# A change to a kernel

A Trainium2 kernel in raw Bass. Each change is traced through the code before it is run; then its result is given, and at the end why.

## The inputs

From the reference program:

~~~python
D_MODEL = 1024
BATCH = 1
SEQ = 512
DEPTH = 2
H_A = 8
HD_A = 64
DILATED_PAIRS = ((128, 1), (512, 4), (2048, 16))
H_B = 8
HD_B = 64
H_C = 8
Q_LORA = 256
KV_LORA = 128
NOPE_C = 64
ROPE_C = 32
V_C = 64
ROPE_THETA = 10000.0
N_BRANCHES = 3
BRANCH_WIDTH = 512
N_BUCKETS = 32
MAX_DISTANCE = 2048
Q_BLOCK = 128
N_GROUPS = 4
EXPERTS_PER_GROUP = 4
N_EXPERTS = 16
TOP_K = 2
D_FF_EXPERT = 256
EPS = 1e-6
IN_SPLIT_SIZES = (3 * H_A * HD_A, 3 * H_B * HD_B, H_B, Q_LORA, KV_LORA, ROPE_C, N_BRANCHES * D_MODEL)
D_IN = 3 * H_A * HD_A + 3 * H_B * HD_B + H_B + Q_LORA + KV_LORA + ROPE_C + N_BRANCHES * D_MODEL
kernel_name = 'hybrid_dilated_fox_mla_hiermoe'
_drawn_inputs = setup_inputs
def setup_inputs(seed: int = 0) -> dict:
    key = jax.random.key(seed)
    ks = jax.random.split(key, 26)
    f32 = jnp.float32
    L = DEPTH
    def dense(k, shape, fan_in):
        return jax.random.normal(k, shape, f32) * fan_in ** -0.5
    def gain(k, shape):
        return 1.0 + 0.05 * jax.random.normal(k, shape, f32)
    x = jax.random.normal(ks[0], (BATCH, SEQ, D_MODEL), f32)
    offset = jax.random.randint(ks[1], (BATCH, 1), 0, 4096, dtype=jnp.int32)
    positions = offset + jnp.arange(SEQ, dtype=jnp.int32)[None, :]
    return {
        'x': x,
        'positions': positions,
        'rel_bias': 0.1 * jax.random.normal(ks[2], (N_BUCKETS, H_A), f32),
        'norm_mix': gain(ks[3], (L, D_MODEL)),
        'w_in': dense(ks[4], (L, D_MODEL, D_IN), D_MODEL),
        'b_forget': 1.0 + 2.0 * jax.random.uniform(ks[5], (L, H_B), f32),
        'gq_a': gain(ks[6], (L, HD_A)),
        'gk_a': gain(ks[7], (L, HD_A)),
        'gq_b': gain(ks[8], (L, HD_B)),
        'gk_b': gain(ks[9], (L, HD_B)),
        'gq_c': gain(ks[10], (L, NOPE_C + ROPE_C)),
        'gk_c': gain(ks[11], (L, NOPE_C + ROPE_C)),
        'norm_cq': gain(ks[12], (L, Q_LORA)),
        'norm_ckv': gain(ks[13], (L, KV_LORA)),
        'w_uq': dense(ks[14], (L, Q_LORA, H_C * (NOPE_C + ROPE_C)), Q_LORA),
        'w_ukv': dense(ks[15], (L, KV_LORA, H_C * (NOPE_C + V_C)), KV_LORA),
        'w_branch': dense(ks[16], (L, N_BRANCHES, BRANCH_WIDTH, D_MODEL), BRANCH_WIDTH),
        'w_out': dense(ks[17], (L, D_MODEL, D_MODEL), D_MODEL),
        'norm_ffn': gain(ks[18], (L, D_MODEL)),
        'w_router_group': dense(ks[19], (L, D_MODEL, N_GROUPS), D_MODEL),
        'b_router_group': 0.01 * jax.random.normal(ks[20], (L, N_GROUPS), f32),
        'w_router_expert': dense(ks[21], (L, D_MODEL, N_EXPERTS), D_MODEL),
        'b_router_expert': 0.01 * jax.random.normal(ks[22], (L, N_EXPERTS), f32),
        'w_expert_gate': dense(ks[23], (L, N_EXPERTS, D_MODEL, D_FF_EXPERT), D_MODEL),
        'w_expert_up': dense(ks[24], (L, N_EXPERTS, D_MODEL, D_FF_EXPERT), D_MODEL),
        'w_expert_down': dense(ks[25], (L, N_EXPERTS, D_FF_EXPERT, D_MODEL), D_FF_EXPERT),
    }
def setup_inputs(seed=0):
    import zlib
    import numpy as np
    out = dict(_drawn_inputs(seed))
    spreads = {}
    factors = {'gq_a': 3.174, 'gk_c': 4.558, 'b_router_group': 2.984, 'b_router_expert': 3.836}
    for name, (base, spread) in spreads.items():
        noise = np.random.default_rng([zlib.crc32(name.encode()), seed]).standard_normal(out[name].shape)
        drawn = base * np.exp(spread * noise) if base else spread * noise
        out[name] = __import__('jax').numpy.asarray(drawn.astype(out[name].dtype))
    for name, factor in factors.items():
        out[name] = (out[name] * factor).astype(out[name].dtype)
    return out
~~~

## The kernel

This version passes the check below. Parts that the changes do not touch are left out, as marked.

~~~python
from contextlib import ExitStack
import math
import numpy as np
import concourse.bass as bass
from concourse import mybir
F32 = mybir.dt.float32
F32R = mybir.dt.float32r
BF16 = mybir.dt.bfloat16
I32 = mybir.dt.int32
ALU = mybir.AluOpType
ACT = mybir.ActivationFunctionType
AX_X = mybir.AxisListType.X
P = 128
D = 1024
SEQ = 512
DEPTH = 2
KD = D // P
NT = SEQ // P
H = 8
HD = 64
BW = H * HD
NOPE, ROPE = 64, 32
QH = NOPE + ROPE
# ... lines 24 to 29 left out
MASKED = -1.0e30
COL_SMALL = 6 * BW
# ... lines 32 to 34 left out
ORDER = [EG * (e % NG) + e // NG for e in range(NE)]
# ... lines 36 to 38 left out
RAW, HL = 4, 3
BIAS_LEN = SEQ + P
def shape_constants():
# ... lines 42 to 50 left out
    scale = math.sqrt(HD)
# ... lines 52 to 56 left out
    mask = np.where(j <= p + SEQ - P, 0.0, MASKED).astype(np.float32)
    sel = np.zeros((3 * 32, H, P), np.float32)
# ... lines 59 to 71 left out
GROUPS = [("qk", 0, KD, BW), ("qk", 1, KD, BW), ("v", 0, KD, BW), ("small", 0, KD, N_SMALL),
# ... lines 73 to 75 left out
for _b in (1, 2):
    for _c in (0, 1):
        GROUPS += [("gate", 2 * _b + _c, KD, 512), ("branch", 2 * _b + _c, 4, 512)]
GROUPS += [("out", 0, KD, 512), ("out", 1, KD, 512)]
PIECES = [(g, k) for g, grp in enumerate(GROUPS) for k in range(grp[2])]
NP_ = len(PIECES)
NORMED = ("qk", "v", "small", "gate")
START = {g: min(s for s, pc in enumerate(PIECES) if pc[0] == g) for g in range(len(GROUPS))}
END = {g: START[g] + GROUPS[g][2] - 1 for g in START}
GID = {(n, i): g for g, (n, i, _, _) in enumerate(GROUPS)}
OUT0 = START[GID["out", 0]]
OUT1 = START[GID["out", 1]]
# ... lines 88 to 108 stand in the diff
POST_LAG = {"qk": 7, "uq": 9, "ukv": 7}
for _j, _p in enumerate(POSTS):
    _e = END[GID[_p]] + POST_LAG[_p[0]] + (3 if _p == ("uq", 1) else 1 if _p == ("ukv", 1) else 0)
    POST_PE.setdefault(_e, []).append((_j, (0, 1)))
    POST_PE.setdefault(_e + (2 if _p[0] == "uq" else 1), []).append((_j, (2, 3)))
def posts_done(j, n):
    return NT * j + n + 1
SMALL_END = END[GID["small", 0]]
C_TR = {SMALL_END + 9: [("cum",)], SMALL_END + 12: [("C", 0)], SMALL_END + 13: [("C", 1)],
        SMALL_END + 14: [("C", 2)]}
# ... lines 119 to 128 stand in the diff
        for key in turns_of(s):
            order[key] = len(order)
    return order
def turns_of(s):
    keys = list(C_TR.get(s, []))
    for j, toks in POST_PE.get(s, []):
        keys += [("Q", j, t) for t in toks]
    return keys
TURN = turn_order()
SOFT = {0: 1.0 / math.sqrt(HD), 1: 1.0 / math.sqrt(HD), 2: 1.0 / math.sqrt(QH)}
def build(nc, t):
    ctx = ExitStack()
    with ctx:
        def sb(name, shape, dt=F32):
            return ctx.enter_context(nc.sbuf_tensor(name, shape, dt))
        def sem(name):
            return ctx.enter_context(nc.semaphore(name))
        bank = [ctx.enter_context(nc.psum_tensor(f"bank{i}", [P, 512], F32)) for i in range(8)]
        acc, sc_bank, turn, o_bank = bank[0:4], bank[4:6], bank[6], bank[7]
        with nc.sbuf_tensor("x_rows", [P, NT, D], F32) as x_rows:
            pass
        oT1 = sb("oT1", [P, 2, 4, SEQ], F32R)
        oT0 = sb("oT0", [P, 2, 4, SEQ], F32R)
# ... lines 152 to 156 left out
        q_c = sb("q_c", [P, H, SEQ])
        bias_a = q_c
        ac = sb("ac", [P, 6144])
        qT_a = ac[:, 0:2048].rearrange("p (c s) -> p c s", c=4)
        kT_a = ac[:, 2048:4096].rearrange("p (c s) -> p c s", c=4)
        v_a = ac[:, 4096:6144].rearrange("p (n c) -> p n c", n=NT)
        kT_c = ac[:, 0:4096].rearrange("p (h s) -> p h s", h=H)
        v_c = v_a
        bqkv = sb("bqkv", [P, 6144])
        qT_b = bqkv[:, 0:2048].rearrange("p (c s) -> p c s", c=4)
        kT_b = bqkv[:, 2048:4096].rearrange("p (c s) -> p c s", c=4)
        v_b = bqkv[:, 4096:6144].rearrange("p (n c) -> p n c", n=NT)
# ... lines 169 to 173 left out
        prob = sb("prob", [P, 2, 512])
        probT = sb("probT", [P, 2, 512])
        cT_kv = sb("cT_kv", [P, 2, 1, SEQ], F32R)
        cT = [oT1[:, :, 0, :], oT1[:, :, 1, :], cT_kv[:, :, 0, :]]
        ident = sb("ident", [P, P])
        tri = gate_t[:, 0, :]
        mask = sb("mask", [P, SEQ])
        sel = sb("sel", [96, H, P], BF16)
        cum = squares[0:96, 0, :]
        cum_b = squares[0:96, 1, 0:SEQ // 2].bitcast(BF16)
        cum_p = sb("cum_p", [96, SEQ], BF16)
# ... lines 185 to 194 left out
        rsh = sb("rsh", [P, NT])
        pw = sb("pw", [P, 32])
        ssq2 = sb("ssq", [P, 2, NT, 8])
# ... lines 198 to 206 stand in the diff
        gcol = sb("gcol", [P, KD])
        ghead = sb("ghead", [P, 6])
# ... lines 209 to 211 left out
        bfg = sb("bfg", [P, H])
# ... lines 213 to 215 left out
        relb = sb("relb", [N_BUCKETS + 1, H])
        r4 = prob[:, 0, 0:128].rearrange("p (q n c) -> p q n c", q=8, n=NT)
        logit_g = prob[:, 0, 176:192].rearrange("p (n c) -> p n c", n=NT)
# ... lines 219 to 294 left out
        pair_in = [[sem(f"pair_in{b}_{j}") for j in range(6)] for b in range(2)]
# ... lines 296 to 300 left out
        ovs = [{n: sem(f"over{l}_{n}") for n in OV} for l in range(DEPTH)]
        S = {n: sem(n) for n in NAMES}
        (gcol_in, gains_in, bias_in, x_again, hi_ready, lo_ready, piece_used, acc_done, acc_read, gate_read, sum_ready,
# ... lines 304 to 309 left out
         hid_turned, hidT_hi, hidT_lo, waits_passed, x_first, x_done, scaled, o_hi, rows_grown,
# ... lines 311 to 319 left out
        for key in sorted(TURN, key=TURN.get):
            if key[0] == "C":
                LO_TURN[key] = len(LO_TURN)
# ... lines 323 to 340 stand in the diff
            "hidT_hi": NE, "hidT_lo": NE, "x_first": NT, "x_done": NT, "rows_grown": 2 * NT,
            "r_ranked": 2, "r_table": 2, "r_homed": 1, "y_zero": 16}
        for i in range(RAW):
            PER_LAYER[f"raw_in{i}"] = 16 * len(range(i, NP_, RAW))
        for b in range(2):
            PER_LAYER[f"xg_in{b}"] = PER_LAYER[f"y_out{b}"] = 16 * NE // 2
            PER_LAYER[f"y_read{b}"] = NE
            for j in range(6):
                PER_LAYER[f"pair_in{b}_{j}"] = (32 if j < 4 else 16) * NE // 2
# ... lines 350 to 352 left out
        def of(s_, value):
            return PER_LAYER[s_.name] * now[0] + value
# ... lines 355 to 388 left out
        def at(ap, layer):
# ... lines 390 to 405 left out
        def multiplied(eng, i):
# ... lines 407 to 409 left out
            return eng.wait_ge(piece_used, of(piece_used, sum(q != END[PIECES[q][0]] for q in range(i + 1))))
# ... lines 411 to 420 left out
        def split_lo(i, width):
            nc.vector.wait_ge(hi_ready, of(hi_ready, i + 1))
            raw_landed(nc.vector, i)
            nc.vector.scalar_tensor_tensor(out=wl[:, i % HL, 0:width], in0=raw[:, i % RAW, 0:width],
                                           scalar=piece_gain(i), in1=wh[:, i % HL, 0:width].bitcast(F32),
                                           op0=ALU.mult, op1=ALU.subtract).then_inc(lo_ready, 1)
# ... lines 427 to 435 left out
        def turned_rows(n, h, part):
            return xT[:, part, 4 * h:4 * h + 4, n * P:(n + 1) * P]
        def turn_hi_of(n, h):
            nc.scalar.wait_ge(wide_done, of(wide_done, 2 * n + h + 1))
            nc.scalar.activation(turned_rows(n, h, 0), turn_bank(n, h)[:].rearrange("p (k s) -> p k s", k=4), ACT.Copy)\
                .then_inc(wide_hi, 1)
        def turn_lo_of(n, h):
            nc.vector.wait_ge(wide_hi, of(wide_hi, 2 * n + h + 1))
            nc.vector.tensor_tensor(turned_rows(n, h, 1), turn_bank(n, h)[:].rearrange("p (k s) -> p k s", k=4),
                                    turned_rows(n, h, 0).bitcast(F32), ALU.subtract).then_inc(wide_lo, 1)
        def tile_parts(half, n):
            ts = slice(n * P, (n + 1) * P)
# ... lines 448 to 453 stand in the diff
        def passes(out, lhs, rhs, start, stop):
            nc.tensor.matmul(out, lhs[0], rhs[0], start=start, stop=False)
# ... lines 456 to 485 left out
        def pair_hi(e, j, par, half):
            pair, landed, count = pair_place(e, j, par, half)
# ... lines 488 to 498 left out
        def pair_lo(e, j, par, half):
            pair, landed, count = pair_place(e, j, par, half)
# ... lines 501 to 537 left out
        def overflow(eng, body, before=None, last=None):
# ... lines 539 to 1173 left out
        def _(sp):
# ... lines 1175 to 1217 left out
            sp.dma_start(mask[:], t["mask"]).then_inc(const_in, 16)
# ... lines 1219 to 1224 left out
            sp.dma_start(bias_dram[:], biasT.unsqueeze(1).broadcast_to([H, 16, BIAS_LEN])).then_inc(bias_out, 16)
            for layer in range(DEPTH):
# ... lines 1227 to 1234 left out
                for i in range(RAW + (2 if layer else 4), NP_):
# ... lines 1236 to 1239 left out
                    if i in X_BACK:
                        n = X_BACK[i]
                        if n == 0:
                            multiplied(sp, END[GID["branch", 3]])
# ... lines 1244 to 1247 left out
                            .then_inc(x_again, 16)
                    load_piece(i)
# ... lines 1250 to 1256 stand in the diff
                        sp.dma_start(rank_of, t["rank_of"]).then_inc(experts_const, 16)
                for e in range(2):
# ... lines 1259 to 1278 left out
        def _(pe):
# ... lines 1280 to 1286 left out
            def left_right_turn(half, n):
                sums_read(pe, GID["out", half], n)
                for k in range(4):
                    kt = 4 * half + k
                    mm = pe.transpose(bank[n if half else 4 + n][:, k * P:(k + 1) * P],
                                      x_rows[:, n, kt * P:(kt + 1) * P], ident[:])
                mm.then_inc(wide_done, 1)
            def router(half, n):
# ... lines 1295 to 1299 left out
                for k in range(4):
                    w = wrs[:, 4 * half + k].rearrange("p a c -> p (a c)")
                    pe.matmul(out, w, hi[:, k, :], start=(half == 0 and k == 0), stop=False)
                    mm = pe.matmul(out, w, lo[:, k, :], start=False, stop=(half == 1 and k == 3))
                if half:
                    mm.then_inc(router_done, 1)
            def logits_turn(n):
                width = 2 * (NG + NE)
                pe.wait_ge(logits_copied, of(logits_copied, n + 1))
                mm = pe.transpose(bank[0][:, n * 64:n * 64 + width], logits_T[:, n * P:(n + 1) * P],
# ... lines 1310 to 1312 left out
            def tiles_turn(layer):
# ... lines 1314 to 1317 left out
                for n_t in range(NT):
# ... lines 1319 to 1322 left out
                    for h in range(2):
                        if n_t == NT - 1:
                            pe.wait_ge(wide_lo, of(wide_lo, h + 1))
                        for k in range(4):
                            kt = 4 * h + k
                            mm = pe.transpose(turn_bank(n_t, h)[:, k * P:(k + 1) * P],
                                              x_rows[:, n_t, kt * P:(kt + 1) * P], ident[:])
                        mm.then_inc(wide_done, 1)
            def wide_turn(kts):
                for kt in kts:
# ... lines 1333 to 1338 left out
                    if kt >= 4:
                        pe.wait_ge(wide_lo, of(wide_lo, KD + kt - 3))
                    for n_t in range(NT):
                        mm = pe.transpose(wide_bank(kt)[:, n_t * P:(n_t + 1) * P],
                                          rows[:, n_t, kt * P:(kt + 1) * P], ident[:])
                    mm.then_inc(wide_done, 1)
            def piece(s, toks):
# ... lines 1346 to 1353 left out
                if k == 0 and toks[0] == 0:
                    if name == "uq":
                        pe.wait_ge(turn_read, of(turn_read, TURN["C", 1] + 1))
                    if name == "ukv":
                        pe.wait_ge(turn_read, of(turn_read, TURN["C", 2] + 1))
                    if name == "branch":
                        pe.wait_ge(o_ready, of(o_ready, NT * (idx // 2 + 1)))
                    if name == "out" and idx == 0:
                        pe.wait_ge(wide_lo, of(wide_lo, KD + KD // 2))
                for n in toks:
# ... lines 1364 to 1370 left out
                    elif name == "branch":
                        o = (oT0, oT1, oT0)[idx // 2]
# ... lines 1373 to 1375 left out
                    mm = passes(acc[n][:, 0:width], lhs, (wh[:, s % HL, 0:width], wl[:, s % HL, 0:width]),
                                k == 0, k == nk - 1)
                    if k == nk - 1:
# ... lines 1379 to 1427 stand in the diff
                    if kind == "scores":
                        scores(n)
                    elif kind == "turn":
                        turn_probs(n)
                    else:
                        weigh(n)
            def other_turn(key):
                n = TURN[key]
                if n:
                    pe.wait_ge(turn_read, of(turn_read, n))
                if key[0] == "cum":
                    pe.wait_ge(fz_dve, of(fz_dve, 6))
                    for n_t in range(NT):
                        mm = pe.matmul(turn[0:96, n_t * P:SEQ], lf96[:, n_t, :], tri[:, 0:SEQ - n_t * P],
                                       start=(n_t == 0), stop=(n_t == NT - 1))
                elif key[0] == "C":
                    c0 = H + key[1] * P
                    pe.wait_ge(c_ready, of(c_ready, 1))
                    for n_t in range(NT):
                        mm = pe.transpose(turn[:, n_t * P:(n_t + 1) * P], small[:, n_t, c0:c0 + P], ident[:])
                else:
                    _, j, n_t = key
                    pe.wait_ge(post_done, of(post_done, posts_done(j, n_t)))
                    for c in range(4):
                        if j < 4:
                            mm = pe.transpose(turn[:, c * P:(c + 1) * P],
                                              head_rows[j % 2][:, n_t, c * P:(c + 1) * P], ident[:])
                        else:
                            mm = pe.transpose(turn[0:QH, c * P:(c + 1) * P],
                                              head_rows[j % 2][:, n_t, c * QH:(c + 1) * QH], ident[:])
                mm.then_inc(turn_done, 1)
            for layer in range(DEPTH):
# ... lines 1460 to 1476 left out
                last = range(NP_ - HL, NP_)
# ... lines 1478 to 1503 left out
        def _(act):
# ... lines 1505 to 1523 left out
            def tile_hi(half, n):
# ... lines 1525 to 1527 left out
                act.activation(tile_parts(half, n)[0], tile_sums(half, n), ACT.Copy).then_inc(wide_hi, 1)
            act.dma_start(ident[:], t["ident"]).then_inc(ident_in, 16)
            for n in range(NT):
                act.dma_start(x_rows[:, n, :], t["x"].rearrange("b (n p) d -> (b n) p d", p=P)[n]).then_inc(last_in[n], 16)
            def bias_rows():
                act.wait_ge(bias_mm, 2)
                half = BIAS_LEN // 2
                for c in range(2):
                    act.activation(biasT[:, c * half:(c + 1) * half], bank[6 + c][0:H, 0:half], ACT.Copy)\
# ... lines 1537 to 1543 left out
            def wide_hi_of(kts):
                for kt in kts:
                    act.wait_ge(wide_done, of(wide_done, KD + kt + 1))
# ... lines 1547 to 1571 stand in the diff
                    act.activation(cum[:], turn[0:96, :], ACT.Copy).then_inc(turn_read, 1)
                elif key[0] == "C":
                    act.wait_ge(sum_ready, of(sum_ready, NT))
                    if now[0]:
                        act.wait_ge(x_moved, 16 * NT * now[0])
                    act.activation(cT[key[1]][:, 0, :], turn[:], ACT.Copy, scale=gc[:, key[1]:key[1] + 1])\
                        .then_inc(turn_hi, 1)
                else:
                    _, j, n_t = key
                    ts = slice(n_t * P, (n_t + 1) * P)
                    if j < 4:
                        dst = (qT_a, kT_a, qT_b, kT_b)[j][:, :, ts]
                        act.activation(dst, turn[:].rearrange("p (c s) -> p c s", c=4), ACT.Copy,
# ... lines 1585 to 1591 stand in the diff
                                       scale=ghead[0:QH, 4 + (j - 4) // 2:5 + (j - 4) // 2]).then_inc(turn_read, 1)
            def squares_of(j):
                width = (512, 4 * QH, 512)[(j - 2) // 2 if j >= 4 else 0]
                for n in range(NT):
                    m = 4 * j + n
                    act.wait_ge(rows_copied, of(rows_copied, m + 1))
# ... lines 1598 to 1601 left out
                    if m == 8:
                        act.wait_ge(cum_split, of(cum_split, 1))
                    act.activation(squares[:, m % 2, 0:width], head_rows[j % 2][:, n, 0:width], ACT.Square)\
# ... lines 1605 to 1611 stand in the diff
                                   ACT.Copy).then_inc(v_copied, 1)
            for layer in range(DEPTH):
                now[0] = layer
# ... lines 1615 to 1621 left out
                for s in range(NP_):
# ... lines 1623 to 1628 left out
                    if s == SMALL_END + 4:
                        act.wait_ge(fz_dve, of(fz_dve, 2))
                        act.activation(fz[:, 2, :], fz[:, 1, :], ACT.Exp, scale=-1.0).then_inc(fz_act, 1)
                        act.wait_ge(fz_act, of(fz_act, 1))
                        act.activation(fz[:, 3, :], fz[:, 2, :], ACT.Ln, bias=1.0).then_inc(fz_act, 1)
# ... lines 1634 to 1640 left out
                    if s == OUT0 + 5:
                        act.wait_ge(wr_split, of(wr_split, 1))
                        act.activation(wrs[:, :, 0, :], wr[:], ACT.Copy).then_inc(wr_split, 1)
                    if s:
                        g = PIECES[s - 1][0]
                        if END[g] == s - 1 and GROUPS[g][0] == "gate":
                            for n in range(NT):
# ... lines 1648 to 1650 left out
                                act.activation(gate_t[:, n, :], acc[n][:], ACT.Tanh, scale=rsh[:, n:n + 1])\
# ... lines 1652 to 1656 left out
                            tile_hi(0, LEFT_TURN[s, n])
                    for key in turns_of(s)[0:1]:
                        turned(key)
# ... lines 1660 to 1672 stand in the diff
                        values_of(VC_AT[s])
                    if s in SQ_AT:
                        squares_of(SQ_AT[s])
                    if s == SMALL_END + 2:
                        act.wait_ge(small_copied, of(small_copied, NT))
                        act.wait_ge(sq_summed, of(sq_summed, 8))
                        for c, (c0, c1) in enumerate(((H, H + Q_LORA), (H + Q_LORA, H + Q_LORA + KV_LORA),
                                                      (H + Q_LORA + KV_LORA, N_SMALL))):
                            for n in range(NT):
# ... lines 1682 to 1684 left out
                                act.activation(squares[:, (m % 4) // 2, 256 * (m % 2):256 * (m % 2) + c1 - c0], small[:, n, c0:c1], ACT.Square,
                                               accum_out=ssc[:, c, n:n + 1]).then_inc(csq_ready, 1)
                def logits_out(n):
                    act.wait_ge(router_done, of(router_done, n + 1))
                    act.activation(logits_T[:, n * P:(n + 1) * P], bank[4 + n][0:2 * (NG + NE), 0:P], ACT.Copy)\
                        .then_inc(logits_copied, 1)
# ... lines 1691 to 1702 left out
        def _(dve):
            nc.vector.memset(relb[:], 1.0).then_inc(set_ready, 1)
            nc.vector.memset(ghead[:], 1.0).then_inc(set_ready, 1)
            def rope_angles():
# ... lines 1707 to 1715 left out
                parts = (6.28125, 0.0019350051879882812, 2 * math.pi - 6.28125 - 0.0019350051879882812)
# ... lines 1717 to 1725 left out
            def tile_lo(half, n):
                dve.wait_ge(wide_hi, of(wide_hi, 2 * KD + 4 * half + n + 1))
                hi, lo = tile_parts(half, n)
                nc.vector.tensor_tensor(lo, tile_sums(half, n), hi.bitcast(F32), ALU.subtract).then_inc(wide_lo, 1)
            def wide_lo_of(kts):
                for kt in kts:
                    dve.wait_ge(wide_hi, of(wide_hi, KD + kt + 1))
# ... lines 1733 to 1762 stand in the diff
                nc.vector.scalar_tensor_tensor(out=cT[k][:, 1, :], in0=turn[:], scalar=gc[:, k:k + 1],
                                               in1=cT[k][:, 0, :].bitcast(F32), op0=ALU.mult,
                                               op1=ALU.subtract).then_inc(turn_read, 1)
            def read_group(g, n):
                name, idx, _, width = GROUPS[g]
                dve.wait_ge(acc_done, of(acc_done, 4 * g + n + 1))
                src = acc[n][:, 0:width]
                if g in POST_AT:
                    j = POST_AT[g]
                    if j >= 2 and n == 0:
                        dve.wait_ge(turn_done, of(turn_done, TURN["Q", j - 2, NT - 1] + 1))
                    if j >= 2 and n == 0 and j - 2 >= 6:
                        dve.wait_ge(v_copied, of(v_copied, 16))
# ... lines 1776 to 1787 left out
                elif name == "branch":
                    b, c = idx // 2, idx % 2
                    cs = slice(512 * c, 512 * (c + 1))
                    if n == 0 and b == 0 and c == 0:
                        dve.wait_ge(turn_done, of(turn_done, TURN["C", 2] + 1))
                        dve.wait_ge(post_done, of(post_done, posts_done(2, NT - 1)))
                    if n == 0 and b == 0 and c == 1:
                        dve.wait_ge(turn_done, of(turn_done, TURN["Q", 6, NT - 1] + 1))
# ... lines 1796 to 1810 left out
            def after_read(g, n):
                name, idx, _, _ = GROUPS[g]
# ... lines 1813 to 1819 left out
            def sums_of(j):
                name = POSTS[j][0]
                ssq = ssq2[:, j % 2]
                for n in range(NT):
                    m = 4 * j + n
                    dve.wait_ge(sq_ready, of(sq_ready, m + 1))
# ... lines 1826 to 1838 left out
            for layer in range(DEPTH):
# ... lines 1840 to 1846 left out
                for s in range(NP_):
# ... lines 1848 to 1854 left out
                            dve.sem_inc(rows_ready, 1)
                    if s in MERGED_TURN:
# ... lines 1857 to 1874 stand in the diff
                        if key in LO_TURN:
                            turned_lo(key)
# ... lines 1877 to 1881 left out
                    if s == OUT0 + 6:
                        dve.wait_ge(wr_split, of(wr_split, 2))
                        nc.vector.tensor_tensor(wrs[:, :, 1, :], wr[:], wrs[:, :, 0, :].bitcast(F32), ALU.subtract)\
# ... lines 1885 to 1894 stand in the diff
                    hf = lambda q: q.rearrange("p (n h) -> p n h", n=NT)
                    if s == SMALL_END + 2:
                        nc.vector.tensor_tensor(hf(z), small[:, :, 0:H],
                                                bfg[:].unsqueeze(1).broadcast_to([P, NT, H]), ALU.add)\
# ... lines 1899 to 1902 left out
                    if s == SMALL_END + 5:
                        dve.wait_ge(fz_act, of(fz_act, 2))
                        nc.vector.scalar_tensor_tensor(out=a, in0=z, scalar=0.0, in1=ln, op0=ALU.min,
                                                       op1=ALU.subtract).then_inc(fz_dve, 1)
# ... lines 1907 to 1909 left out
                        for c in range(3):
                            nc.vector.tensor_copy(lf96[:, :, 32 * c:32 * c + H], hf(a)).then_inc(fz_dve, 1)
                    if s == SMALL_END + 9:
                        dve.wait_ge(turn_read, of(turn_read, TURN["cum",] + 1))
# ... lines 1914 to 1919 left out
                        nc.vector.tensor_copy(cum_p[64:96, :], cum[64:96, :]).then_inc(cum_split, 1)
# ... lines 1921 to 1931 left out
        def _(pool):
            bounds.extend((pool.to_reg(SEQ - 1), pool.to_reg(3 * SEQ - 1)))
            nc.gpsimd.memset(pw[:], -0.5).then_inc(pool_c, 1)
            pool.dma_start(sel[:].rearrange("p h q -> p (h q)"), t["sel"]).then_inc(sel_in, 16)
# ... lines 1936 to 2078 left out
~~~

## The check

Each version is built for the chip and then run in the instruction-level simulator with its race detector on. The run must end, and the outputs must be finite and agree with the reference within bounds. A version can fail by a data race, a semaphore race, a deadlock, NaN or inf, wrong values, a read of memory that it has not written, or a refusal by the build. The simulator fills memory that was never written with NaN and refuses most reads of bytes that still belong to an earlier tile.

## Change 1, to the kernel above

~~~diff
--- before.py
+++ after.py
@@ -88,21 +88,33 @@
 X_BACK = {END[GID["branch", 3]] + RAW + 2 * n: n for n in range(NT)}
 LEFT_TURN = {(OUT1 + 3, 0): 0, (OUT1 + 3, 2): 1, (OUT1 + 4, 0): 2, (OUT1 + 4, 2): 3}
 MERGED_TURN = {OUT0 - 2: range(0, KD // 2), OUT0 + 2: range(KD // 2, KD)}
-PAIRS = [(b, qt, c) for b in range(3) for qt in range(NT) for c in range(H // 2)]
-PAIR_SLOT = []
-_s = END[GID["v", 0]] + 1
-for _b, _qt, _c in PAIRS:
-    PAIR_SLOT.append(_s)
-    _s += 1 if _b == 2 and _qt == 0 else 2
-PAIR_SLOT.append(_s)
+BLOCKS = [[(0, c), (2, c)] for c in range(H // 2)]
+BLOCKS += [[(1, c), (1, c + 1)] for c in range(0, H // 2, 2)]
+BLOCKS += [[(3, c)] for c in range(H // 2)]
+N_VIS = len(BLOCKS)
+OUT_AFTER = {1: 0, 3: 1, 5: 2, N_VIS - 1: 3}
+OUT_OF = [0, 0, 1, 1, 2, 2, 3, 3, 3, 3]
+VISIT_START = [END[GID["v", 0]] + 1, END[GID["v", 1]] + 1, END[GID["branch", 1]] + 1]
+VISITS = [(b, i) for b in range(3) for i in range(N_VIS)]
+def parts_of(v):
+    at, parts = 0, []
+    for qt, c in BLOCKS[VISITS[v][1]]:
+        w = P * (qt + 1)
+        parts.append((qt, c, at, w))
+        at += w
+    assert at == 512
+    return parts
+def first_unit(v):
+    return sum(2 * len(BLOCKS[i]) for _, i in VISITS[:v])
 EVENTS = {}
-for _p, (_b, _qt, _c) in enumerate(PAIRS):
-    _s, _next = PAIR_SLOT[_p], PAIR_SLOT[_p + 1]
-    _turn = (_s, 3) if _next == _s + 1 else (_s + 1, 2)
-    EVENTS.setdefault((_s, 0), []).append(("scores", _p))
-    EVENTS.setdefault(_turn, []).append(("turn", 2 * _p))
-    EVENTS.setdefault(_turn, []).append(("turn", 2 * _p + 1))
-    EVENTS.setdefault((_next, 0), []).append(("weigh", _p))
+O_SLOT = {}
+for _v, (_b, _i) in enumerate(VISITS):
+    _s = VISIT_START[_b] + 3 * _i
+    EVENTS.setdefault((_s, 0), []).append(("scores", _v))
+    EVENTS.setdefault((_s + 2, 0), []).append(("turn", _v))
+    EVENTS.setdefault((_s + 3, 0), []).append(("weigh", _v))
+    if _i in OUT_AFTER:
+        O_SLOT.setdefault(_s + 3, []).append((_b, OUT_AFTER[_i]))
 POSTS = [("qk", 0), ("qk", 1), ("qk", 2), ("qk", 3), ("uq", 0), ("uq", 1), ("ukv", 0), ("ukv", 1)]
 POST_AT = {GID[p]: j for j, p in enumerate(POSTS)}
 POST_PE = {}
@@ -119,10 +131,6 @@
 SQ_AT = {END[GID[p]] + (3 if p in (("uq", 0), ("ukv", 1)) else 2): j for j, p in enumerate(POSTS)}
 SUM_AT = {END[GID[p]] + (3 if p in (("uq", 0), ("ukv", 1)) else 2): j for j, p in enumerate(POSTS)}
 VC_AT = {END[GID["ukv", 0]] + 3: 6, END[GID["ukv", 1]] + 4: 7}
-O_SLOT = {}
-for _p, (_b, _qt, _c) in enumerate(PAIRS):
-    if _c == H // 2 - 1:
-        O_SLOT.setdefault(PAIR_SLOT[_p + 1], []).append((_b, _qt))
 def turn_order():
     order = {}
     for s in range(OUT0):
@@ -198,9 +206,9 @@
         rsq2 = sb("rsq", [P, 2, NT, 8])
         ssc = sb("ssc", [P, 3, NT])
         rsc = sb("rsc", [P, 3, NT])
-        nmax = sb("nmax", [P, 2])
-        den = sb("den", [P, 2])
-        rden = sb("rden", [P, 2])
+        nmax = sb("nmax", [P, 4])
+        den = sb("den", [P, 4])
+        rden = sb("rden", [P, 4])
         rope_t = sb("rope_t", [P, 4, 4 * HALF])
         kr = sb("kr", [P, NT, ROPE])
         fz = sb("fz", [P, 4, NT * H])
@@ -323,18 +331,18 @@
         block = ctx.enter_context(nc.Block())
         N_GAINS = 8 + 4 + 2 + 3 + 2 + 2
         n_gate = sum(grp[0] == "gate" for grp in GROUPS)
-        n_units = 2 * len(PAIRS)
+        n_units = first_unit(len(VISITS))
         PER_LAYER = {
             "gcol_in": 16, "gains_in": 16 * N_GAINS, "bias_in": 16 * H, "x_again": 16 * NT, "hi_ready": NP_,
             "lo_ready": NP_, "piece_used": NP_ - len(GROUPS), "acc_done": NT * len(GROUPS),
             "acc_read": NT * (len(GROUPS) - n_gate), "gate_read": NT * n_gate, "sum_ready": 3 * NT, "scale_ready": 4,
             "rows_ready": NT, "wide_done": 3 * KD, "wide_hi": 3 * KD, "wide_lo": 3 * KD, "turn_done": len(TURN),
             "turn_hi": 3, "turn_read": len(TURN), "scores_done": n_units,
-            "shifted": n_units, "probs_ready": n_units, "pv_done": len(PAIRS), "scaled": n_units, "o_hi": 3 * NT, "probs_turned": n_units,
-            "probT_ready": n_units, "o_ready": 3 * NT, "v_copied": 16, "rows_copied": 32, "sq_ready": 32,
+            "shifted": n_units, "probs_ready": n_units, "pv_done": len(VISITS), "scaled": n_units, "o_hi": 3 * NT, "probs_turned": 2 * len(VISITS),
+            "probT_ready": 2 * len(VISITS), "o_ready": 3 * NT, "v_copied": 16, "rows_copied": 32, "sq_ready": 32,
             "sq_summed": 32, "post_done": posts_done(7, NT - 1), "branch_ready": 4 * 5, "merged": 16, "cum_split": 1,
             "small_copied": NT, "fz_dve": 6, "fz_act": 2, "csq_ready": 3 * NT, "csum_ready": 1, "c_ready": 1,
-            "dve_own": len(PAIRS), "router_done": NT + 1, "logits_copied": NT, "r_act": 2, "r_mask": 1, "r_counted": 2, "r_addr": 2, "r_ctl": 1,
+            "dve_own": len(VISITS), "router_done": NT + 1, "logits_copied": NT, "r_act": 2, "r_mask": 1, "r_counted": 2, "r_addr": 2, "r_ctl": 1,
             "wr_split": 3, "r_pair": 1, "experts_const": 48, "xn_out": 16 * NT, "pair_hi_ready": 6 * NE,
             "pair_lo_ready": 6 * NE, "pair_used": 3 * NE, "h_done": NE, "y_done": 2 * NE, "xg_turned": 2 * NE,
             "xgT_hi": 2 * NE, "xgT_lo": 2 * NE, "th_ready": NE, "hid_ready": NE, "hid_turned": NE,
@@ -448,6 +456,16 @@
             return [(xT[:, a, 4:KD, ts] if half else oT0[:, a, :, ts]) for a in range(2)]
         def tile_sums(half, n):
             return bank[n if half else 4 + n][:].rearrange("p (k s) -> p k s", k=4)
+        def head_block(b, e, part):
+            o = (oT0, oT1, oT0)[b][:, part]
+            if e < 2:
+                return o[:, 2 * e:2 * e + 2, :].rearrange("p c (a t q) -> p c a t q", t=2, q=P)[:, :, :, 0, :]
+            qt = (1, 3)[e - 2]
+            return o[:, :, qt * P:(qt + 1) * P]
+        def head_sums(e):
+            if e < 2:
+                return o_bank[:].rearrange("p (c a q) -> p c a q", c=2, a=2)
+            return o_bank[:].rearrange("p (c s) -> p c s", c=4)
         def keep_warm(spare, n):
             for _ in range(n):
                 nc.tensor.transpose(spare[:, 0:P], ident[:], ident[:])
@@ -1250,7 +1268,7 @@
                     if i == START[GID["gate", 2]]:
                         sp.dma_start(ytok[0:SEQ], t["zeros"].broadcast_to([SEQ, D])).then_inc(y_zero, 16)
                     if i == OUT0:
-                        sp.wait_ge(pv_done, of(pv_done, len(PAIRS)))
+                        sp.wait_ge(pv_done, of(pv_done, len(VISITS)))
                         sp.dma_start(grow, t["norm_ffn"][layer:layer + 1, :].broadcast_to([P, D]))\
                             .then_inc(experts_const, 16)
                         sp.dma_start(tri2, t["tri"][:, 0:2 * P]).then_inc(experts_const, 16)
@@ -1379,49 +1397,55 @@
                         mm.then_inc(acc_done, 1)
                 if toks[-1] == NT - 1 and k < nk - 1:
                     mm.then_inc(piece_used, 1)
-            def scores(p):
-                b, qt, c = PAIRS[p]
-                w = P * (qt + 1)
-                qs = slice(qt * P, (qt + 1) * P)
-                out = [sc_bank[h][:, 0:w] for h in range(2)]
-                if p:
-                    pe.wait_ge(probT_ready, of(probT_ready, 2 * p))
-                if (qt, c) == (0, 0):
+            def scores(v):
+                b, i = VISITS[v]
+                if v:
+                    pe.wait_ge(probT_ready, of(probT_ready, 2 * v))
+                if i == 0:
                     pe.wait_ge(turn_read, of(turn_read, TURN["Q", (1, 3, 7)[b], NT - 1] + 1))
                     if b == 1:
                         pe.wait_ge(sel_in, 16)
                         pe.wait_ge(cum_split, of(cum_split, 1))
                 if b == 1:
                     for h in range(2):
-                        pe.matmul(out[h], sel[:, 2 * c + h, :], cum_p[:, 0:w], start=True, stop=False)
+                        for qt, c, col, w in parts_of(v):
+                            pe.matmul(sc_bank[h][:, col:col + w], sel[:, 2 * c + h, :], cum_p[:, 0:w],
+                                      start=(col == 0), stop=False)
+                for qt, c, col, w in parts_of(v):
+                    qs = slice(qt * P, (qt + 1) * P)
+                    for h in range(2):
+                        out = sc_bank[h][:, col:col + w]
+                        if b < 2:
+                            q, k = (qT_a, kT_a) if b == 0 else (qT_b, kT_b)
+                            r = slice(h * HD, (h + 1) * HD)
+                            pe.matmul(out, q[r, c, qs], k[r, c, 0:w], start=(b == 0), stop=True)\
+                                .then_inc(scores_done, 1)
+                        else:
+                            pe.matmul(out, q_c[0:QH, 2 * c + h, qs], kT_c[0:QH, 2 * c + h, 0:w], start=True, stop=True)\
+                                .then_inc(scores_done, 1)
+            def turn_probs(v):
+                per = 2 * len(parts_of(v))
                 for h in range(2):
-                    if b < 2:
-                        q, k = (qT_a, kT_a) if b == 0 else (qT_b, kT_b)
-                        r = slice(h * HD, (h + 1) * HD)
-                        pe.matmul(out[h], q[r, c, qs], k[r, c, 0:w], start=(b == 0), stop=True).then_inc(scores_done, 1)
-                    else:
-                        pe.matmul(out[h], q_c[0:QH, 2 * c + h, qs], kT_c[0:QH, 2 * c + h, 0:w], start=True, stop=True)\
-                            .then_inc(scores_done, 1)
-            def turn_probs(u):
-                qt = PAIRS[u // 2][1]
-                pe.wait_ge(scaled, of(scaled, u + 1))
-                for kt in range(qt + 1):
-                    mm = pe.transpose(sc_bank[u % 2][:, kt * P:(kt + 1) * P],
-                                      prob[:, u % 2, kt * P:(kt + 1) * P], ident[:])
-                mm.then_inc(probs_turned, 1)
-            def weigh(p):
-                b, qt, c = PAIRS[p]
-                v = (v_a, v_b, v_c)[b]
-                if (qt, c) == (0, 0):
+                    pe.wait_ge(scaled, of(scaled, first_unit(v) + per - 1 + h))
+                    for kt in range(NT):
+                        mm = pe.transpose(sc_bank[h][:, kt * P:(kt + 1) * P], prob[:, h, kt * P:(kt + 1) * P], ident[:])
+                    mm.then_inc(probs_turned, 1)
+            def weigh(v):
+                b, i = VISITS[v]
+                val = (v_a, v_b, v_c)[b]
+                if i == 0:
                     pe.wait_ge(v_copied, of(v_copied, (4, 8, 16)[b]))
-                if c == 0 and p:
-                    pe.wait_ge(o_ready, of(o_ready, p // 4))
-                pe.wait_ge(probT_ready, of(probT_ready, 2 * p + 2))
-                for kt in range(qt + 1):
-                    for h in range(2):
-                        col = (2 * c + h) * HD
-                        mm = pe.matmul(o_bank[h * HD:(h + 1) * HD, c * P:(c + 1) * P], v[:, kt, col:col + HD],
-                                       probT[:, h, kt * P:(kt + 1) * P], start=(kt == 0), stop=(kt == qt))
+                if v and i in (0, 2, 4, 6):
+                    pe.wait_ge(o_ready, of(o_ready, NT * b + OUT_OF[i]))
+                pe.wait_ge(probT_ready, of(probT_ready, 2 * v + 2))
+                for j, (qt, c, col, w) in enumerate(parts_of(v)):
+                    block = c if qt == 3 else 2 * (i % 2) + j
+                    for kt in range(qt + 1):
+                        for h in range(2):
+                            vc = (2 * c + h) * HD
+                            mm = pe.matmul(o_bank[h * HD:(h + 1) * HD, block * P:(block + 1) * P],
+                                           val[:, kt, vc:vc + HD], probT[:, h, col + kt * P:col + (kt + 1) * P],
+                                           start=(kt == 0), stop=(kt == qt))
                 mm.then_inc(pv_done, 1)
             def attend(s, pos):
                 for kind, n in EVENTS.get((s, pos), []):
@@ -1547,25 +1571,26 @@
                     if kt == 0:
                         multiplied(act, END[GID["gate", 5]])
                     act.activation(xT[:, 0, kt, :], wide_bank(kt)[:], ACT.Copy, scale=0.5).then_inc(wide_hi, 1)
-            def expo(u):
-                w = P * (PAIRS[u // 2][1] + 1)
-                act.wait_ge(shifted, of(shifted, u + 1))
-                act.activation(prob[:, u % 2, 0:w], prob[:, u % 2, 0:w], ACT.Exp, scale=-1.0,
-                               bias=nmax[:, u % 2:u % 2 + 1],
-                               accum_out=den[:, u % 2:u % 2 + 1]).then_inc(probs_ready, 1)
-            def probs_turn(u):
-                w = P * (PAIRS[u // 2][1] + 1)
-                act.wait_ge(probs_turned, of(probs_turned, u + 1))
-                act.activation(probT[:, u % 2, 0:w], sc_bank[u % 2][:, 0:w], ACT.Copy).then_inc(probT_ready, 1)
-            def heads_hi(b, qt):
-                o = (oT0, oT1, oT0)[b]
-                act.wait_ge(pv_done, of(pv_done, 4 * (NT * b + qt + 1)))
-                if b == 2 and qt == 0:
+            def expo(v):
+                u = first_unit(v)
+                for j, (_, _, col, w) in enumerate(parts_of(v)):
+                    for h in range(2):
+                        m = 2 * j + h
+                        act.wait_ge(shifted, of(shifted, u + m + 1))
+                        act.activation(prob[:, h, col:col + w], prob[:, h, col:col + w], ACT.Exp, scale=-1.0,
+                                       bias=nmax[:, m:m + 1], accum_out=den[:, m:m + 1]).then_inc(probs_ready, 1)
+            def probs_turn(v):
+                for h in range(2):
+                    act.wait_ge(probs_turned, of(probs_turned, 2 * v + h + 1))
+                    act.activation(probT[:, h, :], sc_bank[h][:], ACT.Copy).then_inc(probT_ready, 1)
+            def heads_hi(b, e):
+                last = [i for i in OUT_AFTER if OUT_AFTER[i] == e][0]
+                act.wait_ge(pv_done, of(pv_done, N_VIS * b + last + 1))
+                if b == 2 and e == 0:
                     multiplied(act, END[GID["branch", 1]])
-                if b == 1 and qt == 0:
+                if b == 1 and e == 0:
                     multiplied(act, END[GID["uq", 1]])
-                act.activation(o[:, 0, :, qt * P:(qt + 1) * P],
-                               o_bank[:].rearrange("p (c s) -> p c s", c=4), ACT.Copy).then_inc(o_hi, 1)
+                act.activation(head_block(b, e, 0), head_sums(e), ACT.Copy).then_inc(o_hi, 1)
             def turned(key):
                 act.wait_ge(turn_done, of(turn_done, TURN[key] + 1))
                 if key[0] == "cum":
@@ -1585,7 +1610,7 @@
                                        scale=ghead[:, j:j + 1]).then_inc(turn_read, 1)
                     else:
                         if n_t == 0:
-                            act.wait_ge(pv_done, of(pv_done, 4 * NT))
+                            act.wait_ge(pv_done, of(pv_done, N_VIS))
                         full = q_c if j < 6 else kT_c
                         dst = full[0:QH, 4 * (j % 2):4 * (j % 2) + 4, ts]
                         act.activation(dst, turn[0:QH, :].rearrange("p (c s) -> p c s", c=4), ACT.Copy,
@@ -1605,7 +1630,7 @@
                         .then_inc(sq_ready, 1)
             def values_of(j):
                 if j == 6:
-                    act.wait_ge(pv_done, of(pv_done, 4 * NT))
+                    act.wait_ge(pv_done, of(pv_done, N_VIS))
                 for n in range(NT):
                     act.activation(v_c[:, n, 256 * (j - 6):256 * (j - 5)].rearrange("p (h c) -> p h c", h=4),
                                    head_rows[j % 2][:, n, :].rearrange("p (h c) -> p h c", h=4)[:, :, NOPE:],
@@ -1660,13 +1685,12 @@
                     for pos in range(NT):
                         for kind, n in EVENTS.get((s, pos), []):
                             if kind == "scores":
-                                expo(2 * n)
-                                expo(2 * n + 1)
+                                expo(n)
                             elif kind == "turn":
                                 probs_turn(n)
                         if pos == 0:
-                            for b, qt in O_SLOT.get(s, []):
-                                heads_hi(b, qt)
+                            for b, e in O_SLOT.get(s, []):
+                                heads_hi(b, e)
                     for key in turns_of(s)[1:]:
                         turned(key)
                     if s in VC_AT:
@@ -1733,30 +1757,30 @@
                     hi = xT[:, 0, kt, :].bitcast(F32)
                     nc.vector.scalar_tensor_tensor(out=xT[:, 1, kt, :], in0=wide_bank(kt)[:], scalar=0.5, in1=hi,
                                                    op0=ALU.mult, op1=ALU.subtract).then_inc(wide_lo, 1)
-            def shift(u):
-                b, qt, c = PAIRS[u // 2]
-                h = 2 * c + u % 2
-                w = P * (qt + 1)
+            def shift(v, m):
+                b, _ = VISITS[v]
+                qt, c, col, w = parts_of(v)[m // 2]
+                h, u = m % 2, first_unit(v) + m
                 dve.wait_ge(scores_done, of(scores_done, u + 1))
                 if u == 0:
                     dve.wait_ge(bias_in, of(bias_in, 16 * H))
-                add = bias_a[:, h, SEQ - w:] if b == 0 else mask[:, SEQ - w:]
-                nc.vector.tensor_tensor_reduce(prob[:, u % 2, 0:w], sc_bank[u % 2][:, 0:w], add, -SOFT[b], 3.0e38,
-                                               ALU.add, ALU.min, nmax[:, u % 2:u % 2 + 1]).then_inc(shifted, 1)
-            def scale(p):
-                w = P * (PAIRS[p][1] + 1)
-                dve.wait_ge(probs_ready, of(probs_ready, 2 * p + 2))
-                nc.vector.reciprocal(rden[:], den[:]).then_inc(dve_own, 1)
-                dve.wait_ge(dve_own, of(dve_own, p + 1))
-                for h in range(2):
-                    nc.vector.tensor_scalar(prob[:, h, 0:w], prob[:, h, 0:w], rden[:, h:h + 1], None, ALU.mult)\
-                        .then_inc(scaled, 1)
-            def heads_lo(b, qt):
-                o = (oT0, oT1, oT0)[b]
-                qs = slice(qt * P, (qt + 1) * P)
-                dve.wait_ge(o_hi, of(o_hi, NT * b + qt + 1))
-                nc.vector.tensor_tensor(o[:, 1, :, qs], o_bank[:].rearrange("p (c s) -> p c s", c=4),
-                                        o[:, 0, :, qs].bitcast(F32), ALU.subtract).then_inc(o_ready, 1)
+                add = bias_a[:, 2 * c + h, SEQ - w:] if b == 0 else mask[:, SEQ - w:]
+                nc.vector.tensor_tensor_reduce(prob[:, h, col:col + w], sc_bank[h][:, col:col + w], add, -SOFT[b], 3.0e38,
+                                               ALU.add, ALU.min, nmax[:, m:m + 1]).then_inc(shifted, 1)
+            def scale(v):
+                parts, u = parts_of(v), first_unit(v)
+                n_m = 2 * len(parts)
+                dve.wait_ge(probs_ready, of(probs_ready, u + n_m))
+                nc.vector.reciprocal(rden[:, 0:n_m], den[:, 0:n_m]).then_inc(dve_own, 1)
+                dve.wait_ge(dve_own, of(dve_own, v + 1))
+                for m in range(n_m):
+                    _, _, col, w = parts[m // 2]
+                    nc.vector.tensor_scalar(prob[:, m % 2, col:col + w], prob[:, m % 2, col:col + w], rden[:, m:m + 1],
+                                            None, ALU.mult).then_inc(scaled, 1)
+            def heads_lo(b, e):
+                dve.wait_ge(o_hi, of(o_hi, NT * b + e + 1))
+                nc.vector.tensor_tensor(head_block(b, e, 1), head_sums(e), head_block(b, e, 0).bitcast(F32),
+                                        ALU.subtract).then_inc(o_ready, 1)
             def turned_lo(key):
                 dve.wait_ge(turn_hi, of(turn_hi, LO_TURN[key] + 1))
                 k = key[1]
@@ -1857,18 +1881,22 @@
                         wide_lo_of(MERGED_TURN[s])
                     g = PIECES[s - 1][0] if s else None
                     ended = s and s != OUT0 and END[g] == s - 1 and GROUPS[g][0] != "gate"
-                    pair = [n for pos in range(NT) for kind, n in EVENTS.get((s, pos), []) if kind == "scores"]
+                    visit = [n for pos in range(NT) for kind, n in EVENTS.get((s, pos), []) if kind == "scores"]
                     if ended:
                         read_group(g, 0)
                         read_group(g, 1)
-                    for p in pair:
-                        shift(2 * p)
+                    for v in visit:
+                        shift(v, 0)
                     if ended:
                         read_group(g, 2)
-                    for p in pair:
-                        shift(2 * p + 1)
+                    for v in visit:
+                        shift(v, 1)
                     if ended:
                         read_group(g, 3)
+                    for v in visit:
+                        for m in range(2, 2 * len(parts_of(v))):
+                            shift(v, m)
+                    if ended:
                         for n in range(NT):
                             after_read(g, n)
                     for key in turns_of(s):
@@ -1885,10 +1913,10 @@
                             .then_inc(wr_split, 1)
                     if s == OUT1 + 2:
                         route_constants(dve)
-                    for p in pair:
-                        scale(p)
-                    for b, qt in O_SLOT.get(s, []):
-                        heads_lo(b, qt)
+                    for v in visit:
+                        scale(v)
+                    for b, e in O_SLOT.get(s, []):
+                        heads_lo(b, e)
                     if s in SUM_AT:
                         sums_of(SUM_AT[s])
                     z, a, ln = fz[:, 0, :], fz[:, 1, :], fz[:, 3, :]
~~~

### Trace

1. Hunks in order.
- Schedule: `PAIRS` becomes 30 `VISITS` per layer, each filling 512 columns; new `EVENTS`, `O_SLOT`, `VISIT_START`.
- Old `O_SLOT` removed.
- `nmax`, `den`, `rden` grow to [P, 4].
- `PER_LAYER` counts for `pv_done`, `probs_turned`, `probT_ready`, `dve_own`, `n_units`.
- `head_block`, `head_sums`: new views of `oT0`/`oT1` and `o_bank`.
- SP wait on `pv_done` becomes 30.
- PE `scores`, `turn_probs`, `weigh`: two parts share each `sc_bank[h]` (banks 4, 5).
- ACT `expo`, `probs_turn`, `heads_hi`; two `pv_done` waits become `N_VIS`; loop calls.
- DVE `shift`, `scale`, `heads_lo`; loop calls.

2. Parts and counts. Visits 0-3 have (qt 0, col 0, w 128) and (qt 2, col 128, w 384). Visits 4-5 have two of w 256. Visits 6-9 have one of w 512. All sum to 512, so the assert holds. Units per branch: 6·4 + 4·2 = 32, total 96, equal to the old 2·48. `scores_done`, `shifted`, `probs_ready` and `scaled` each get one increment per (part, h), which matches. `probs_turned` and `probT_ready` get 2 per visit = 60; `pv_done` and `dve_own` get 30; `o_hi` and `o_ready` get 4 per branch = 12 = `3 * NT`. The per-layer constants agree.

3. `scores`, visit 0 (b = 0), in PE issue order:
- M1: `sc_bank[0][:, 0:128]`, `scores_done` → 1
- M2: `sc_bank[1][:, 0:128]`, → 2
- M3: `sc_bank[0][:, 128:512]`, → 3
- M4: `sc_bank[1][:, 128:512]`, → 4

No `pe.wait_ge` stands inside the loop `for qt, c, col, w in parts_of(v)`. On DVE, `shift(0, 0)` runs `dve.wait_ge(scores_done, of(scores_done, u + 1))` with u = 0, so it waits for 1, then reads `sc_bank[0][:, 0:128]` on 128 partitions.

Is that read ordered against M3, which writes the same bank? The read waits for M1 only. M3 waits for nothing from DVE: the only PE waits in `scores` are `probT_ready` (the previous visit), `turn_read`, `sel_in` and `cum_split`, all before M1. The columns are disjoint (0:128 against 128:512), but bank 4 and all four quadrants are common. The Trainium skill, "PSUM — Partial Sum Buffer", states that two engines on the same bank and quadrant at once collide even at different addresses, and that PSUM is to be guarded by bank, not by address. In the old code each bank took one final matmul per pair, and that matmul's increment released the reader. Now a PE write to the bank follows the releasing increment with no edge to the reader. This is an unordered PE write and DVE read on one bank.

4. Same question for bank 5. `shift(0, 1)` waits for `scores_done` ≥ 2 and reads `sc_bank[1][:, 0:128]`, while M4 writes `sc_bank[1][:, 128:512]` and increments to 4. Nothing joins them either. The pattern recurs for visits i = 0..5 of every branch: at v = 14 (b = 1, i = 4) `first_unit` = 32 + 16 = 48, `shift(14, 0)` waits for 49, and the write to `sc_bank[0][:, 256:512]` gives 51. For v = 0 the extra `bias_in` wait can delay the read in time, but it is a DMA count and does not order it after M3. Whether `read_group(g, 0)` ahead of it waits on a later PE count depends on the position of `attend` in the PE loop, whose lines are left out. Slots without an ended group have no such wait in the printed lines. Visits 6-9 have one write per bank and are clean.

5. Written-bits in `sc_bank`. For b = 0 and b = 2 each matmul has `start=True`; M3 clears the bits of bank 4 but leaves M1's data, and nothing accumulates. For b = 1: the `sel` matmul at col 0 has `start=True` and clears the bank, the one at col 128 or 256 finds clear bits and overwrites, and the q·k matmuls with `start=False` add onto set bits. By the written bits alone the values are right.

6. `turn_probs(v)`: wait `scaled` ≥ `first_unit + per - 1 + h`. For v = 0, per = 4: h = 0 waits for 3 (m = 0, 1, 2 done, both h = 0 parts scaled), h = 1 waits for 4. For v = 6 (first_unit 24, per 2): 25 and 26. The chain `scores_done` → `shifted` → `probs_ready` ≥ u + n_m → `scaled` puts all shifts of both banks before the transposes. `probs_turn` waits 2v + h + 1 and reads bank h, while the PE writes the other bank. The next `scores` waits `probT_ready` ≥ 2v. Closed by those waits.

7. Reuse of `prob`, `probT`, `den`. `shift` of visit v+1 writes `prob` after `scores_done`, which follows `probT_ready` of v, which follows the transposes that read `prob`. `probT` is rewritten after `probs_turned` of v+1; the PE issues `weigh(v)` at slot s+3 ahead of `scores(v+1)` (appended first to the same `EVENTS` key), and the Trainium skill, "TensorE: Matmul & The Clock Gate", states matmuls finish in program order. `reciprocal` reads `den[:, 0:n_m]` only, all written by `expo` of that visit.

8. `weigh` and `o_bank`. i = 0 writes blocks 0, 1 as (qt 0, c 0), (qt 2, c 0); i = 1 writes blocks 2, 3. `head_sums(0)` is (c, a, q); `head_block(b, 0, ·)` takes c 0:2 and columns a·256 + q, which are qt 0 and qt 2. These match. i = 4, 5 give blocks 0..3 = c 0..3 at qt 1; i = 6..9 give block c at qt 3. Within the partitions of one h (its own quadrants), each group finishes before the next `start=True`. The wait `o_ready` ≥ 4b + `OUT_OF[i]`: v = 2 waits 1, v = 10 waits 4, v = 26 waits 11, each the preceding `heads_lo`. `heads_hi(0, 0)` waits `pv_done` ≥ 2, and `heads_hi(2, 3)` waits 30.

9. Slots and deadlock. A branch spans 31 slots. Branch 0 starts at 24 (8 + 8 + 8 pieces) and its last weigh is at 54. `VISIT_START[1]` and `[2]` depend on `GROUPS` lines 73 to 75, which are left out. If two branches overlapped in slots so far that `scores` came ahead of the earlier branch's last turn, it would wait for `probT_ready` out of order. The same holds for `pv_done` ≥ 10 in `turned` and `values_of`, and `o_ready` ≥ 4, 8, 12 in the branch pieces. These cannot be settled from the printed lines; any such stall would come after slot 24.

10. Legality and space. The new operands are views with at most three free dims and a unit last step; each DVE op has at most one PSUM input. Growth is 24 bytes per partition.

11. Weighing. The first fault met is in steps 3 and 4: `shift(v, 0)` and `shift(v, 1)` read banks 4 and 5 after counts u+1 and u+2, while the second part's matmuls into the same banks have no ordering with those reads. It exists on every schedule, from the first two-part visits of layer 0. A slot-order deadlock (step 9) is only possible and comes later. The remaining doubt is whether the detector tracks PSUM by bank or by byte. The forecast is a data race in the form of a PSUM bank conflict.

Verdict before the run: it fails with a data race (chance of passing: 14 in 100).

### Result

The version failed with a data race.

~~~text
PsumBankConflict: PSUM bank conflict (core 0): DVE READ(bank4) and the earlier PE WRITE(bank4) both use PSUM bank 4, partitions 0-31, and nothing orders them: the earlier instruction is PE instruction #371 and engine DVE is only synchronized with PE instructions through #369.
Prior Instruction I-1879 :  PE Matmult out=[dt.float32@bank4_set+128:[[512, 128], [1, 384]]] in=[dt.float32@ac_set+2048:[[6144, 64], [1, 384]], dt.float32@ac_set+256:[[6144, 64], [1, 128]]] start_tensor_calc=True stop_tensor_calc=True tile_size=(64, 128) tile_position=(0, 0)  update:S[scores_done]++1
Current Instruction I-14124 : DVE TENSOR_TENSOR_REDUCE_ADD_MIN wait:S[bias_in]>=128 out=[dt.float32@prob_set:[[1024, 128], [1, 128]], dt.float32@nmax_set:[[4, 128], [1, 1]]] in=[dt.float32@bank4_set:[[512, 128], [1, 128]], dt.float32@q_c_set+384:[[4096, 128], [1, 128]], 300000000000000000000000000000000000000, -0.125] isa_opcode=174 verify=True op_name=TENSOR_TENSOR_REDUCE_ADD_MIN rd1_en=True subdim=0 shape=CustomDveShape.TTSS imm2=0.0 row=1 perf_max=0 stateful=False 
~~~

## Why change 1 failed

Another version passed the same check. Against the failing version (the hunks that bear on the fault; 2 others are left out):

~~~diff
--- before.py
+++ after.py
@@ -337,7 +337,7 @@
             "lo_ready": NP_, "piece_used": NP_ - len(GROUPS), "acc_done": NT * len(GROUPS),
             "acc_read": NT * (len(GROUPS) - n_gate), "gate_read": NT * n_gate, "sum_ready": 3 * NT, "scale_ready": 4,
             "rows_ready": NT, "wide_done": 3 * KD, "wide_hi": 3 * KD, "wide_lo": 3 * KD, "turn_done": len(TURN),
-            "turn_hi": 3, "turn_read": len(TURN), "scores_done": n_units,
+            "turn_hi": 3, "turn_read": len(TURN), "scores_done": 2 * len(VISITS),
             "shifted": n_units, "probs_ready": n_units, "pv_done": len(VISITS), "scaled": n_units, "o_hi": 3 * NT, "probs_turned": 2 * len(VISITS),
             "probT_ready": 2 * len(VISITS), "o_ready": 3 * NT, "v_copied": 16, "rows_copied": 32, "sq_ready": 32,
             "sq_summed": 32, "post_done": posts_done(7, NT - 1), "branch_ready": 4 * 5, "merged": 16, "cum_split": 1,
@@ -1418,15 +1418,15 @@
                         if b < 2:
                             q, k = (qT_a, kT_a) if b == 0 else (qT_b, kT_b)
                             r = slice(h * HD, (h + 1) * HD)
-                            pe.matmul(out, q[r, c, qs], k[r, c, 0:w], start=(b == 0), stop=True)\
-                                .then_inc(scores_done, 1)
+                            mm = pe.matmul(out, q[r, c, qs], k[r, c, 0:w], start=(b == 0), stop=(b == 0 or col + w == 512))
                         else:
-                            pe.matmul(out, q_c[0:QH, 2 * c + h, qs], kT_c[0:QH, 2 * c + h, 0:w], start=True, stop=True)\
-                                .then_inc(scores_done, 1)
+                            mm = pe.matmul(out, q_c[0:QH, 2 * c + h, qs], kT_c[0:QH, 2 * c + h, 0:w],
+                                           start=True, stop=True)
+                        if col + w == 512:
+                            mm.then_inc(scores_done, 1)
             def turn_probs(v):
-                per = 2 * len(parts_of(v))
                 for h in range(2):
-                    pe.wait_ge(scaled, of(scaled, first_unit(v) + per - 1 + h))
+                    pe.wait_ge(scaled, of(scaled, first_unit(v) + len(parts_of(v)) * (h + 1)))
                     for kt in range(NT):
                         mm = pe.transpose(sc_bank[h][:, kt * P:(kt + 1) * P], prob[:, h, kt * P:(kt + 1) * P], ident[:])
                     mm.then_inc(probs_turned, 1)
@@ -1759,9 +1759,9 @@
                                                    op0=ALU.mult, op1=ALU.subtract).then_inc(wide_lo, 1)
             def shift(v, m):
                 b, _ = VISITS[v]
-                qt, c, col, w = parts_of(v)[m // 2]
-                h, u = m % 2, first_unit(v) + m
-                dve.wait_ge(scores_done, of(scores_done, u + 1))
+                parts, u = parts_of(v), first_unit(v) + m
+                h, (qt, c, col, w) = m // len(parts), parts[m % len(parts)]
+                dve.wait_ge(scores_done, of(scores_done, 2 * v + h + 1))
                 if u == 0:
                     dve.wait_ge(bias_in, of(bias_in, 16 * H))
                 add = bias_a[:, 2 * c + h, SEQ - w:] if b == 0 else mask[:, SEQ - w:]
~~~

`scores` increments `scores_done` on every part's matmul, in the order (part 0, h 0), (part 0, h 1), (part 1, h 0), (part 1, h 1). `shift(0, 0)` waits for `u + 1` = 1 and reads `sc_bank[0][:, 0:128]`. The message agrees: DVE is synchronized through PE #369, and #371, two instructions later, writes bank 4 at offset 128 over 384 columns, with nothing ordering it against the read. The columns are disjoint; the bank and quadrant are shared. The rule is in the message and in the Trainium skill, "PSUM — Partial Sum Buffer": two engines must not touch one bank and quadrant at once, whatever the addresses. In the passing kernel each bank's incrementing matmul was its last write before the read.

The repair increments only under `if col + w == 512:`, waits for `2 * v + h + 1`, and sets the per-layer count to `2 * len(VISITS)`. Each read then follows the last write to its own bank, since matmuls finish in program order, and the remaining PE write goes to the other bank. This is a cure. A chip would be harmed when the two overlap in time: the same PSUM page reports an error status and wrong data for colliding readers (not run here).

The trace in hindsight. Step 3 decided it: it listed the four matmuls of visit 0, set the wait for count 1 against the third matmul, which is the second into bank 4, and named the pair that the message reports. One detail is false: step 4 gives visits 6-9 one write per bank, but for b = 1 the `sel` matmul writes each bank before the q·k matmul. Those visits are still clean, since the incrementing matmul is the last write to its bank. The result settles the doubt of step 11: between two engines the detector tracks PSUM by bank and quadrant, since the columns 0:128 and 128:512 are disjoint. Step 9 left the slot-order deadlock open on left-out lines; the passing version ends and its printed hunks leave the schedule unchanged, so that stall likely does not occur in the simulator (two of its hunks are not printed). The bank 5 twin of step 4 was not reported; the repair removes it with the same wait. Step 4's remark on `read_group(g, 0)` rested on left-out PE loop lines.

To carry over. When a change packs several matmul outputs into one PSUM bank and quadrant, check that each reader on another engine waits for the increment of the last matmul into them, not only the one that wrote its columns, or that the later matmuls wait for the reader.
